# A change to a kernel

A Trainium2 kernel in raw Bass. Each change is traced through the code before it is run; then its result is given, and at the end why.

## The inputs

From the reference program:

~~~python
D_MODEL = 2048
BATCH = 1
SEQ = 256
DEPTH = 2
N_A = DEPTH // 2
N_B = DEPTH - N_A
SSM_WIDTH = D_MODEL
SSM_GROUP = 16
SSM_GROUPS = SSM_WIDTH // SSM_GROUP
SSM_STATE = 64
N_HEADS = 16
N_KV = 4
HPG = N_HEADS // N_KV
HEAD_DIM = D_MODEL // N_HEADS
ATT_WIDTH = N_HEADS * HEAD_DIM
N_BRANCH = 3
CMP_LEN = 32
CMP_STRIDE = 16
SEL_LEN = 64
SEL_TOPK = 16
WINDOW = 512
WIN_QBLOCK = 128
SEL_QCHUNK = 32
SEL_BONUS = 1e3
NEG = -1e30
EPS = 1e-6
DEPTH_2 = 1
GDN_HEADS = 8
GDN_HEAD_DIM = 128
GDN_WIDTH = GDN_HEADS * GDN_HEAD_DIM
GDN_CONV = 4
GDN_CHUNK = 64
MOBA_HEADS = 8
MOBA_HEAD_DIM = 128
MOBA_WIDTH = MOBA_HEADS * MOBA_HEAD_DIM
MOBA_BLOCK = 256
MOBA_TOPK = 3
MOBA_Q_CHUNK = 16
REL_BUCKETS = 32
REL_MAX_DIST = 2048
D_FF = ((8 * D_MODEL // 3 + 255) // 256) * 256
PROJ_SPLITS = (GDN_WIDTH,) * 4 + (GDN_HEADS,) * 2 + (MOBA_WIDTH,) * 3 + (D_MODEL,) * 2
D_PROJ = sum(PROJ_SPLITS)
RMS_EPS = 1e-6
NEG_INF = -1e30
_drawn_inputs = setup_inputs
def setup_inputs(seed=0):
    out = dict(first_inputs(seed))
    for name, value in second_inputs(seed + 1).items():
        if name != "x":
            out[name + "_2"] = value
    return out
def setup_inputs(seed=0):
    import zlib
    import numpy as np
    out = dict(_drawn_inputs(seed))
    spreads = {}
    factors = {'norm_g': 8.0,
     'mod_b': 8.0,
     'ssm_lam_re': 8.0,
     'ssm_b_glu': 8.0,
     'kv_norm_g': 8.0,
     'kv_mod_b': 8.0,
     'cmp_pe': 8.0,
     'cmp_b1': 8.0,
     'cmp_b2': 26.499,
     'q_norm_w_2': 6.084,
     'k_norm_w_2': 5.703}
    for name, (base, spread) in spreads.items():
        noise = np.random.default_rng([zlib.crc32(name.encode()), seed]).standard_normal(out[name].shape)
        drawn = base * np.exp(spread * noise) if base else spread * noise
        out[name] = __import__('jax').numpy.asarray(drawn.astype(out[name].dtype))
    for name, factor in factors.items():
        out[name] = (out[name] * factor).astype(out[name].dtype)
    return out
~~~

## The kernel

This version passes the check below. Parts that the changes do not touch are left out, as marked.

~~~python
import math
from contextlib import ExitStack
import numpy as np
import concourse.bass as bass
import concourse.mybir as mybir
F32 = mybir.dt.float32
ALU = mybir.AluOpType
ACT = mybir.ActivationFunctionType
AX_X = mybir.AxisListType.X
ds = bass.ds
P = 128
T = 256
TT = T // P
D = 2048
KD = D // P
QUARTER = KD // 4
RING = 4
SLOT_COLS = 256
SLOT = KD * SLOT_COLS
G, N, CG = 128, 64, 16
STILES = G * N // P
SBLOCKS = STILES // 4
HEADS, KV, HPG, DH = 16, 4, 4, 128
NCMP, CMP_LEN, CMP_STRIDE = 15, 32, 16
GH, CH = 8, 64
# ... lines 26 to 41 left out
for _name, _n in COLS:
    COL[_name] = (sum(n for _, n in COLS[:len(COL)]), _n)
NCOLS = sum(n for _, n in COLS)
CONSTS = [("ident", 128), ("causal", 256), ("cum", 128), ("same", 128), ("decay_neg", 128),
          ("strict", 64), ("cmp_neg", 30), ("cmp_one", 30), ("iota", 256)]
CON = {}
# ... lines 48 to 64 stand in the diff
LBASE = {n: sum(c for _, c in LATE[:k]) for k, (n, _) in enumerate(LATE)}
LCOUNT = dict(LATE)
LSLOTS = sum(c for _, c in LATE)
EARLY = sum(n for _, n in ORDER)
# ... lines 69 to 71 left out
SPLIT_INDEX = {x: m for m, x in enumerate(SPLITS)}
# ... lines 73 to 75 left out
def build(nc, t):
    ctx = ExitStack()
    with ctx:
        def sb(name, shape):
            return ctx.enter_context(nc.sbuf_tensor(name, shape, F32))
        def sem(name):
            return ctx.enter_context(nc.semaphore(name))
        ring = sb("ring", [P, RING, SLOT])
        xT = sb("xT", [P, KD, T])
        hT = sb("hT", [P, KD, T])
        arena = sb("arena", [P, 6 * 4096])
# ... lines 87 to 93 left out
        w_gate = sb("w_gate", [P, KD, 48])
        w_beta = sb("w_beta", [P, KD, 16])
# ... lines 96 to 100 left out
        mod = sb("mod", [P, 128])
        gain = sb("gain", [P, KD])
        rstd = sb("rstd", [P, T])
        small = sb("small", [P, 328])
        bank = [ctx.enter_context(nc.psum_tensor(f"bank{k}", [P, 512], F32)) for k in range(RING)]
        aux = ctx.enter_context(nc.psum_tensor("aux", [P, 2048], F32))
        def B(k, lo=0, n=4096):
            return arena[:, 4096 * k + lo:4096 * k + lo + n]
        def tiles(ap):
            return ap.rearrange("p (j n) -> p j n", n=T)
        def col(name, lo=0, n=None):
            o, m = COL[name]
            return cols[:, o + lo:o + lo + (m - lo if n is None else n)]
# ... lines 114 to 116 left out
        ident = cst("ident")
        def A(k, lo=0, n=512):
            return aux[:, 512 * k + lo:512 * k + lo + n]
# ... lines 120 to 123 left out
        SH0, SC0, GT0, KSH, KSC, SH1, SC1, GT1 = (mod[:, 16 * k:16 * k + 16] for k in range(8))
        cols_in = sem("cols_in")
        x_in = sem("x_in")
        x_again = sem("x_again")
        params_in = sem("params_in")
        weights_in = [sem(f"weights_in{k}") for k in range(RING)]
        products = sem("products")
        slot_free = [sem(f"slot_free{k}") for k in range(RING)]
        acc_ready = sem("acc_ready")
        acc_used = sem("acc_used")
        c_ready = sem("c_ready")
# ... lines 135 to 141 stand in the diff
        h_ready = sem("h_ready")
        x_ready = sem("x_ready")
        stored = sem("stored")
        def wait_free(eng, n, r):
            eng.wait_ge(slot_free[n % RING], r + n // RING + 1)
        def wait_landed(eng, n, r):
            eng.wait_ge(weights_in[n % RING], 16 * r + 16 * (n // RING + 1))
        def load(sp, n, r, src):
            dst, from_ = src
            wait_free(sp, n, r)
# ... lines 152 to 159 stand in the diff
                    for x, (n, r) in enumerate(mod_slots(name, i, p)):
                        load(sp, n, r, mod_src(i, 2 * PAIRS[name] + 2 * p + x))
# ... lines 162 to 167 left out
        def tiles_of(name, count=SLOT):
            view = t["t_" + name]
            def src(i, k):
                from_ = view[k:k + 1] if isinstance(i, int) and i == 0 else view[ds(4 * i + k, 1)]
                return (lambda slot: slot[:, 0:count]), from_.rearrange("o p n -> (o p) n")
            return src
        def steps(eng, name, body, count=None):
            count = DENSE[name] if count is None else count
            if count // 4 > 1:
                with eng.Fori(0, count // 4) as i:
                    for k in range(4):
                        body(i, k)
            else:
                for k in range(count - count % 4):
                    body(0, k)
            for k in range(count - count % 4, count):
                body(0, k)
# ... lines 185 to 190 stand in the diff
            wait_landed(pe, n, r)
            wait_free(pe, n, r)
            return n % RING
        def dense(pe, name, act, kd=KD, ready=None):
            def body(i, k):
                s = slot_ready(pe, name, i, k)
                w = ring[:, s, :].rearrange("p (j n) -> p j n", n=SLOT_COLS)
                for f in range(2):
                    for j in range(kd):
                        if ready and k == 0 and f == 0 and j % ready[2] == 0:
                            pe.wait_ge(ready[0], ready[1] + j // ready[2] + 1)
                        last = nc.tensor.matmul(bank[s][:, T * f:T * f + T], w[:, j, P * f:P * f + P], act[:, j, :],
                                                start=j == 0, stop=j == kd - 1)
                last.then_inc(products, 1)
            if name not in TURNS:
                steps(pe, name, body)
                return
            pairs = DENSE[name] // 2
            for m in range(DENSE[name]):
                body(m // 4, m % 4)
# ... lines 211 to 216 stand in the diff
            for f in range(2):
                for j in range(KD):
                    if ready and f == 0 and j % QUARTER == 0:
                        pe.wait_ge(ready[0], ready[1] + j // QUARTER + 1)
                    last = nc.tensor.matmul(bank[s][:, T * f:T * f + T], w[:, j, P * f:P * f + P], act[:, j, :],
                                            start=j == 0, stop=j == KD - 1)
            last.then_inc(products, 1)
        def dense_piece(s, act, first, count):
# ... lines 225 to 229 left out
            if first + count == 2 * KD:
                last.then_inc(products, 1)
        def dense_rows(pe, name, act):
            def body(i, k):
# ... lines 234 to 239 left out
                last.then_inc(products, 1)
# ... lines 241 to 244 left out
        def mod_pair(dve, name, i, k):
# ... lines 246 to 260 left out
            for s in (s0, s1):
                nc.vector.nop().then_inc(slot_free[s], 1)
        def mod_columns(pe, name, i, k):
            def column(x, f):
                at = 512 * MOD_BANK[name] + 4 * k + 2 * x + f
                return aux[:, slice(8 * i + at, 8 * i + at + 1) if isinstance(i, int) else ds(8 * i + at, 1)]
            pe.wait_ge(acc_ready, 2 * i + TURNS[name] + k + 1)
            for x in range(2):
                for f in range(2):
                    last = nc.tensor.matmul(column(x, f), ACC[name][:, k % 2, x, P * f:P * f + P], ones[:, 0:1],
                                            start=True, stop=True)
            last.then_inc(acc_used, 1)
# ... lines 273 to 280 left out
            nc.vector.tensor_tensor(mod[:, at:at + 16], A(MOD_BANK[name], 0, 16), col("mod_b", at, 16), ALU.add)
            dve.drain()
        def mod_rows(n, out):
            w = ring[:, n % RING, :].rearrange("p (j n) -> p j n", n=SLOT_COLS)
            for a in range(KD // 4):
                for q in range(4):
                    j = 4 * a + q
                    last = nc.tensor.matmul(out[32 * q:32 * q + 32, :], c_act[:, j:j + 1].to_broadcast([P, 32]), w[:, j, :],
                                            start=a == 0, stop=a == KD // 4 - 1)
            last.then_inc(rows_ready_m, 1)
        def mod_row_columns(stage, dst):
            for f in range(2):
                last = nc.tensor.matmul(dst[:, f:f + 1], stage[:, P * f:P * f + P], sel[:], start=True, stop=True)
            last.then_inc(cols_ready, 1)
# ... lines 295 to 302 left out
        def drain_to(act, name, dst, func=ACT.Copy, scale=1.0):
            def body(i, k):
                s = product_ready(act, name, i, k)
                at = slice(2 * k, 2 * k + 2) if isinstance(i, int) else ds(8 * i + 2 * k, 2)
                nc.scalar.activation(dst[:, at, :], bank[s][:].rearrange("p (f n) -> p f n", f=2), func,
                                     scale=scale).then_inc(slot_free[s], 1)
            steps(act, name, body)
        def wait_drained(eng, name):
            n = BASE[name] + COUNT[name] - 1
            eng.wait_ge(slot_free[n % RING], n // RING + 2)
# ... lines 313 to 341 left out
        SUMS = {"out": 1, "o": 2, "out2": 3}
# ... lines 343 to 403 left out
        GAINED = {"o": B(5), "out2": B(3)}
        gained_ready = sem("gained_ready")
        def pe_ahead(pe, name, w, out):
            x, ready = tiles(GAINED[name]), 8 * (SUMS[name] - 2)
# ... lines 408 to 472 left out
        def dve_rstd(dve, k):
            dve.wait_ge(std_ready, k + 1)
            nc.vector.reciprocal(rstd[:], rstd[:])
            dve.drain()
        def dve_modulated(dve, dst, g, scale, shift, r=None, signal=True):
# ... lines 478 to 539 left out
        def late_load(sp, name, k, count=SLOT):
# ... lines 541 to 546 left out
        def late_stream(sp, name, first=0, last=None):
# ... lines 548 to 556 left out
        def late_plain(pe, name, k, act, first=0, count=None, ready=None, rows=False):
# ... lines 558 to 575 left out
        def late_weights(name, k):
            n, half = LBASE[name] + k, late_half(name)
            return late_raw[n % LRING][:, 0:512 * half].rearrange("p (j a f n) -> p a f j n", a=2, f=2, n=P)
        def late_two_sums(name, k):
            m, half = SPLIT_INDEX[name, k], late_half(name)
# ... lines 581 to 591 left out
        def late_split(pe, name, k, x, t_all, halves, first=0, count=None):
            n, m, half = LBASE[name] + k, SPLIT_INDEX[name, k], late_half(name)
# ... lines 594 to 635 left out
        def dve_sums(dve, name, k, parts=(0, 1)):
# ... lines 637 to 639 left out
            if 0 in parts:
                if m == 0:
                    wait_early(dve, (EARLY + LRING) % RING)
# ... lines 643 to 657 left out
        def dve_join(dve, name, k, to):
            v, n, m = nc.vector, LBASE[name] + k, SPLIT_INDEX[name, k]
            one, two = late_bank(n)
            dst = to.rearrange("p f n -> p (f n)")
# ... lines 662 to 704 left out
        _flat = w_gate[:].rearrange("p j n -> p (j n)")
# ... lines 706 to 708 left out
                    E[:, 1024:2048].rearrange("p (j n) -> p j n", n=P)]
# ... lines 710 to 716 stand in the diff
                             (small[64:128, 0:64], t["log_step"][1:2, :].to_broadcast([64, 64]))):
                sp.dma_start(dst, src).then_inc(cols_in, 16)
            for dst, src in ((con[:, 0:NCON], t["con"]), (xT[:], t["xT"])):
                sp.dma_start(dst, src).then_inc(x_in, 16)
# ... lines 721 to 728 stand in the diff
                sp.dma_start(dst, src).then_inc(params_in, 16)
        def act_start(act):
            for k in range(RING):
                act.nop().then_inc(slot_free[k], 1)
            act.wait_ge(cols_in, 48)
            nc.scalar.activation(c_act[:], col("c"), ACT.Silu).then_inc(c_ready, 1)
        def dve_start(dve):
            nc.vector.memset(ones[:], 1.0)
            nc.vector.memset(eps[:], EPS)
            dve.wait_ge(x_in, 32)
# ... lines 739 to 800 stand in the diff
        dt, mag, turns, c_re, c_im = (small[:, 64 * k:64 * k + 64] for k in range(5))
# ... lines 802 to 810 left out
        bT_ready = sem("bT_ready")
        bT_kept = sem("bT_kept")
# ... lines 813 to 823 left out
        k0_ready = sem("k0_ready")
# ... lines 825 to 834 left out
        def dve_ssm_params(dve):
# ... lines 836 to 885 left out
            v.tensor_tensor(t4, t3, c_im, ALU.mult)
            v.tensor_tensor(t5, t2, c_re, ALU.mult)
            dve.drain()
            v.tensor_tensor(t6, t0, t1, ALU.subtract)
            v.tensor_tensor(t7, t4, t5, ALU.add)
# ... lines 891 to 897 stand in the diff
                v.tensor_tensor(g(re), g(x_re), bc(a_re, 2 * CG), ALU.mult)
# ... lines 899 to 904 stand in the diff
                dve.drain()
                v.tensor_tensor(im, im, tmp, ALU.add)
# ... lines 907 to 923 stand in the diff
                    last = nc.tensor.matmul(A(2 + m, 32 * b, 32)[32 * k:32 * k + 32, :], BB[2 + m][:, at], c[:, at],
                                            start=True, stop=True)
# ... lines 926 to 933 stand in the diff
            dve.drain()
# ... lines 935 to 940 left out
        def act_trig(act, b):
# ... lines 942 to 950 left out
            nc.scalar.activation(COS[b % 2], COS[b % 2], ACT.Copy, scale=-2.0, bias=1.0).then_inc(trig_ready, 1)
# ... lines 952 to 959 left out
        def act_ssm(act):
            def finish(b):
                act.wait_ge(ysum_ready, b + 1)
                nc.scalar.activation(u_all[:, b, :], u_all[:, b, :], ACT.Gelu_apprx_tanh).then_inc(y_kept, 1)
            for b in range(SBLOCKS):
# ... lines 965 to 968 left out
                if b % 2:
                    i, k, n, m, row, turn = z_place(b)
# ... lines 971 to 978 stand in the diff
            nc.scalar.activation(B(1), B(1), ACT.Silu).then_inc(z_kept, 1)
        def pe_ssm(pe):
# ... lines 981 to 990 left out
            def outputs(b):
# ... lines 992 to 1000 left out
                for m, (c, z, r) in enumerate(((CA_RE, zc, 0), (CA_RE, zs, 1), (CA_IM, zs, 0), (CA_IM, zc, 1))):
                    for k in range(4):
                        rows, at = slice(32 * k, 32 * k + 32), 32 * (4 * b + k)
                        nc.tensor.matmul(y[rows, 1:P], c[:, at:at + 32], z[:, k, r, 0:P - 1], start=False, stop=m == 3)
                for m, (c, z, r) in enumerate(((C_RE, zc, 0), (C_RE, zs, 1), (C_IM, zs, 0), (C_IM, zc, 1))):
                    for k in range(4):
# ... lines 1007 to 1013 stand in the diff
                    outputs(b - 1)
                if b + 1 < SBLOCKS:
# ... lines 1016 to 1020 left out
                if b % 2 == 0:
                    if m:
                        old, old_turn = row_place(m - 1)
                        wait_free(pe, old + RING, old_turn)
# ... lines 1025 to 1029 left out
            wait_free(pe, row + RING, turn)
            mod_row_columns(rstd[:], z_rows[:, 256 + 14:256 + 16])
        def dve_turns(dve, b):
            dve.wait_ge(turns_ready, b + 1)
            nc.vector.tensor_scalar(ROUNDED, PH, ROUND, ROUND, ALU.add, ALU.subtract).then_inc(rounded, 1)
        def dve_ssm(dve):
# ... lines 1036 to 1040 left out
            v.nop().then_inc(bu_used, 1)
            dve_turns(dve, 1)
            for b in range(SBLOCKS):
# ... lines 1044 to 1048 left out
                dve.wait_ge(frac_ready, min(b + 2, SBLOCKS))
# ... lines 1050 to 1067 left out
                v.tensor_tensor(zc[:, :, 0, :], z[:, :, 0, :], co3, ALU.mult)
                v.scalar_tensor_tensor(zc[:, :, 1, :], z[:, :, 1, :], -1.0, co3, ALU.mult, ALU.mult)
# ... lines 1070 to 1076 stand in the diff
        def pool_ssm(pool):
            g = nc.gpsimd
            def turns_of(b):
# ... lines 1080 to 1086 left out
                g.tensor_tensor(PH, PH, ROUNDED, ALU.subtract).then_inc(frac_ready, 1)
            pool.wait_ge(angle_ready, 1)
            pool.wait_ge(x_in, 32)
            pool.wait_ge(h_ready, 4)
# ... lines 1091 to 1100 left out
        def act_glu(act):
            s_all = tiles(B(2))
            def body(i, k):
# ... lines 1104 to 1110 left out
                last.then_inc(slot_free[s], 1)
            steps(act, "glu", body)
        def dve_glu(dve):
            for s in range(DENSE["glu"]):
# ... lines 1115 to 1120 left out
                dve.wait_ge(slot_free[n % RING], r + n // RING + 2)
# ... lines 1122 to 1124 left out
        def pool_glu(pool):
            pool.wait_ge(y_kept, SBLOCKS)
# ... lines 1127 to 1138 left out
        vg = W[:, 1024:1536].rearrange("p (b t n) -> p b t n", b=2, t=TT)
        vcg = W[0:NCMP, 1536:1664]
# ... lines 1141 to 1147 stand in the diff
        vc_kept = sem("vc_kept")
        gates_ready = sem("gates_ready")
# ... lines 1150 to 1170 left out
        def act_kv(act):
            drain_to(act, "kv", tiles(B(4)))
            def body(i, k):
                s = product_ready(act, "kvrow", i, k)
                nc.scalar.copy(v_row[:, k // 2, :, SLOT_COLS * (k % 2):SLOT_COLS * (k % 2) + SLOT_COLS],
                               bank[s][:].rearrange("p (t n) -> p t n", t=TT)).then_inc(slot_free[s], 1)
            steps(act, "kvrow", body)
        def dve_cmp_in(dve):
            wait_drained(dve, "kv")
# ... lines 1180 to 1185 left out
        def pe_cmp(pe):
            pe.wait_ge(cmp_ready, 1)
            for k in range(2):
# ... lines 1189 to 1194 left out
                last.then_inc(products, 1)
# ... lines 1196 to 1201 left out
        def act_cmp(act):
            for k in range(2):
                s = product_ready(act, "cmp", 0, k)
                nc.scalar.activation(hid[:, k, :], bank[s][:, 0:60], ACT.Gelu_apprx_tanh,
                                     bias=col("cmp_b1", k, 1)).then_inc(hid_act, 1)
                act.wait_ge(hid_act, k + 1)
                act.nop().then_inc(slot_free[s], 1)
            act.wait_ge(cmp_out, 1)
            nc.scalar.activation(kcT, A(1, 0, 60), ACT.Identity, bias=col("cmp_b2", 0, 1)).then_inc(kc_kept, 1)
        def dve_cmp(dve):
            dve.wait_ge(cmp_out, 1)
            nc.vector.tensor_tensor(vcr.rearrange("p (h d) -> p h d", h=KV),
# ... lines 1214 to 1219 stand in the diff
                    last = nc.tensor.matmul(A(3, T, T)[32 * q:32 * q + 32, :], w_gate[:, k, first:first + 32], hT[:, k, :],
# ... lines 1221 to 1230 left out
        def act_gates_raw(act):
            act.wait_ge(gates_summed, 1)
            nc.scalar.copy(gate_rows, A(3, T, T)).then_inc(gates_raw, 1)
# ... lines 1234 to 1244 left out
        def dve_zc(dve):
            nc.vector.tensor_tensor(gate_fold, ident[:, 0:64], ident[:, 64:128], ALU.add).then_inc(folds_ready, 1)
# ... lines 1247 to 1709 left out
        def sp_solve(sp):
# ... lines 1711 to 1717 left out
            src = Ls.rearrange("h c j i -> (h c) (j i)")
            for c in range(4):
                dst = arena[:, 5 * 4096:6 * 4096]
                dst = bass.AP(tensor=dst.tensor, offset=dst[c:c + 1].offset, ap=[[dst.ap[0][0] * 4, 32], [1, 4096]])
# ... lines 1722 to 1837 left out
        def dve_scan(dve):
# ... lines 1839 to 1843 left out
            for h in range(GH):
                dve.wait_ge(h2_staged, h + 1)
                dve.wait_ge(rows_ready, h + 1)
                for f in range(TT):
                    r = slice(P * f, P * f + P)
                    v.tensor_scalar(kbg[:, r], A(0, P * f, P), scal[:, f:f + 1], None, ALU.mult)
                    for c in range(2):
                        half = slice(CH * c, CH * c + CH)
# ... lines 1852 to 1912 left out
        def dve_norms(dve):
# ... lines 1914 to 1922 left out
            for s in range(2):
# ... lines 1924 to 1930 left out
                v.scalar_tensor_tensor(r, r, (q_scaled, col("k_norm"))[s], aux[:], ALU.mult, ALU.mult).then_inc(norm_used, 1)
# ... lines 1932 to 1935 left out
            v.scalar_tensor_tensor(x, x, col("o_norm"), aux[:], ALU.mult, ALU.mult).then_inc(norm_used, 1)
# ... lines 1937 to 1949 left out
        rel_ready = sem("rel_ready")
# ... lines 1951 to 1959 stand in the diff
            sp.wait_ge(head_done, GH + 1)
# ... lines 1961 to 1967 left out
        def sp_bias(sp):
            sp.wait_ge(rel_out, 32)
            sp.wait_ge(norm_sums, 1)
            R = t["scratch_R"]
            sp.dma_start(B(2, 3072, 2 * P), t["flips"]).then_inc(bias_in, 16)
            for f, first, n in ((0, 0, P), (1, P, T)):
                src = bass.AP(tensor=R.tensor, offset=P - P * f, ap=[[1, P], [512, GH], [1, n]])
                sp.dma_start(bias[:, :, first:first + n], src).then_inc(bias_in, 16)
# ... lines 1976 to 1981 left out
        def act_bias(act):
            act.wait_ge(rel_ready, 1)
            nc.scalar.copy(by_dist[0], A(3, 0, T)[0:GH])
            nc.scalar.copy(by_dist[1], A(3, T, T)[0:GH]).then_inc(rel_kept, 1)
        def act_qkb(act):
            act.wait_ge(conv_ready, 6)
            for name, dst in (("qb", tiles(B(0, 0, 2048))), ("kb", tiles(B(0, 2048, 2048)))):
                for s in range(LCOUNT[name]):
                    late_drain(act, name, s, two_tiles(dst, s))
            for s in range(LCOUNT["vb"]):
                if s == 3:
                    act_bias(act)
                late_drain(act, "vb", s, vb_row[:, :, SLOT_COLS * s:SLOT_COLS * s + SLOT_COLS])
# ... lines 1995 to 2004 left out
        def act_moba(act):
            for u, (g, f) in enumerate(MB):
# ... lines 2007 to 2010 left out
                nc.scalar.copy(mPT[:, 0:512 * (f + 1)], aux[:, 1024:1024 + 512 * (f + 1)]).then_inc(pT_kept, 1)
# ... lines 2012 to 2113 left out
        HALF = KD // 2
        PAIRED = KF // 2
        CHUNKS = [(0, HALF), (HALF, HALF), (2 * HALF, PAIRED - 2 * HALF)]
# ... lines 2117 to 2142 left out
        def weights(n, half=HALF):
            return ffn_slot[n % FRING][:, 0:4 * half * P].rearrange("p (j a f n) -> p a f j n", a=2, f=2, n=P)
        def sums(n, half=HALF):
            return [x[:, 0:half * P].rearrange("p (j n) -> p j n", n=P) for x in combo[n % 2]]
        def sp_ffn(sp):
            def load(n, from_, half=HALF):
                sp.dma_start(ffn_slot[n % FRING][:, 0:4 * half * P], from_).then_inc(f_in[n % FRING], 16)
# ... lines 2150 to 2160 left out
            with sp.Fori(0, LOOPS_DOWN) as i:
                for r in range(6):
                    first, half = CHUNKS[r % 3]
# ... lines 2164 to 2166 left out
        def pe_products(n, pair, half, x, halves, begins=True, ends=True):
# ... lines 2168 to 2178 left out
        def pe_ffn(pe):
# ... lines 2180 to 2193 left out
            with pe.Fori(0, LOOPS_DOWN) as i:
                for r in range(6):
                    m, c = r // 3, r % 3
                    first, half = CHUNKS[c]
# ... lines 2198 to 2222 left out
        def dve_combos(dve, n, landed, used, half=HALF):
# ... lines 2224 to 2307 left out
        @block.sync
# ... lines 2309 to 2319 stand in the diff
            stream(sp, "kvrow", tiles_of("kvrow"))
            stream(sp, "cmp", tiles_of("cmp"))
            stream_mixed(sp, "q", tiles_of("q"), mod_tiles)
# ... lines 2323 to 2339 left out
            for q in range(4):
                at = slice(QUARTER * q, QUARTER * q + QUARTER)
                sp.wait_ge(x_ready, 1 + 3 * 8 + QUARTER // 2 * (q + 1))
                sp.dma_start(t["out"][:, at, :], xT[:, at, :]).then_inc(stored, 16)
            sp.wait_ge(stored, 16 * 4)
        @block.tensor
# ... lines 2346 to 2352 stand in the diff
            pe_residual(pe, "out", tiles(B(2)), (glu_ready, 0, 2))
            dense(pe, "kv", tiles(B(0)), ready=(h_ready, 4, QUARTER))
            dense_rows(pe, "kvrow", tiles(B(0)))
            pe_cmp(pe)
            dense(pe, "q", hT, ready=(h_ready, 8, QUARTER))
# ... lines 2358 to 2364 left out
            for s in range(LCOUNT["gdn"]):
# ... lines 2366 to 2369 left out
                if s == AHEAD - 1:
                    pe.wait_ge(h_ready, 16)
# ... lines 2372 to 2420 left out
        def _(act):
            act_start(act)
# ... lines 2423 to 2430 stand in the diff
            act_kv(act)
            act_cmp(act)
            drain_to(act, "q", q_all, ACT.Copy, SCALE)
# ... lines 2434 to 2479 left out
        def _(pool):
# ... lines 2481 to 2486 left out
        def _(dve):
            dve_start(dve)
# ... lines 2489 to 2503 stand in the diff
            dve_cmp(dve)
# ... lines 2505 to 2507 left out
            nc.vector.tensor_tensor(gain[:], col("final_g"), col("mix_g"), ALU.mult)
# ... lines 2509 to 2561 left out
def ring_tiles(x, w_qg, w_in, kv):
    def cut(w):
        return w.reshape(-1, P, w.shape[1] // SLOT_COLS, SLOT_COLS).transpose(2, 1, 0, 3).reshape(w.shape[1] // SLOT_COLS, P, -1)
    def part(w, first, name):
        return cut(w[:, first:first + SLOT_COLS * (COUNT | LCOUNT)[name]])
    z_first = D + 48
# ... lines 2568 to 2574 stand in the diff
        "q": cut(w_qg[:, 0:D]), "zc": part(w_qg, z_first, "zc"),
        "zs": zs.reshape(2, 4, 2, P, SLOT).swapaxes(0, 1).reshape(16, P, SLOT),
        "o": cut(x["nsa_w_o"][0]), "gdn": part(w_in, 0, "gdn"), "za": part(w_in, 3072, "za"),
        "qb": part(w_in, 4112, "qb"), "kb": part(w_in, 4112 + D // 2, "kb"), "vb": part(w_in, 6160, "vb"),
        "ga": part(w_in, 7184, "ga"), "gb": part(w_in, 9232, "gb"), "gb2": part(w_in, 9232 + D // 2, "gb2"),
# ... lines 2580 to 2583 left out
def lay_out(x):
# ... lines 2585 to 2602 left out
    kv = x["w_kv"].reshape(D, 6, 512)[:, [0, 1, 2, 4, 3, 5]].reshape(D, 3072)
# ... lines 2604 to 2622 left out
    out |= {"t_" + n: w for n, w in ring_tiles(x, w_qg, w_in, kv).items()}
# ... lines 2624 to 2639 left out
~~~

## The check

Each version is built for the chip and then run in the instruction-level simulator with its race detector on. The run must end, and the outputs must be finite and agree with the reference within bounds. A version can fail by a data race, a semaphore race, a deadlock, NaN or inf, wrong values, a read of memory that it has not written, or a refusal by the build. The simulator fills memory that was never written with NaN and refuses most reads of bytes that still belong to an earlier tile.

## Change 1, to the kernel above

~~~diff
--- before.py
+++ after.py
@@ -48,17 +48,18 @@
 for _name, _n in CONSTS:
     CON[_name] = (sum(n for _, n in CONSTS[:len(CON)]), _n)
 NCON = sum(n for _, n in CONSTS)
-ORDER = [("mod0", 16), ("u", 16), ("z", 16), ("glu", 16), ("out", 16), ("kv", 16), ("kvrow", 4),
+ORDER = [("mod0", 20), ("u", 8), ("z", 16), ("glu", 16), ("out", 16), ("kv", 16), ("kvrow", 4),
          ("cmp", 2), ("q", 16)]
 BASE = {}
 for _name, _n in ORDER:
     BASE[_name] = sum(n for _, n in ORDER[:len(BASE)])
 COUNT = dict(ORDER)
 MIXED = ("u", "z", "glu", "out", "kv", "q")
-DENSE = {n: 0 if n == "mod0" else c // 2 if n in MIXED else c for n, c in ORDER}
+DENSE = {n: 0 if n == "mod0" else 8 if n == "u" else c // 2 if n in MIXED else c for n, c in ORDER}
 PBASE = {n: sum(DENSE[m] for m, _ in ORDER[:k]) for k, (n, _) in enumerate(ORDER)}
 PAIRS = {"mod0": 0} | {n: 8 + 4 * k for k, n in enumerate(MIXED)}
 ROWS = ("mod0", "z")
+MOD0 = 16
 LATE = [("zc", 8), ("zs", 16), ("o", 8), ("gdn", 12), ("za", 4), ("qb", 4), ("kb", 4), ("vb", 4),
         ("ga", 8), ("gb", 4), ("gb2", 4), ("bra", 8), ("brb", 8), ("out2", 8)]
 LRING = 3
@@ -135,7 +136,6 @@
         sel_ready = sem("sel_ready")
         rows_ready_m = sem("rows_ready_m")
         cols_ready = sem("cols_ready")
-        mod_ready = sem("mod_ready")
         sq_ready = sem("sq_ready")
         ms_ready = sem("ms_ready")
         std_ready = sem("std_ready")
@@ -152,8 +152,39 @@
             sp.dma_start(dst(ring[:, n % RING, :]), from_).then_inc(weights_in[n % RING], 16)
         def stream(sp, name, src):
             steps(sp, name, lambda i, k: load(sp, BASE[name] + k, i, src(i, k)), COUNT[name])
-        def stream_mod0(sp, src):
-            steps(sp, "mod0", lambda i, k: load(sp, BASE["mod0"] + k, i, src(i, k)), COUNT["mod0"])
+        def mod0_slot(m):
+            q, x = m // QUARTER, m % QUARTER
+            return 5 * q + x, 8 * (x // 2) + 2 * q + x % 2
+        def whole(name, k):
+            return (lambda slot: slot[:, 0:SLOT]), t["t_" + name][k]
+        def stream_mod0(sp):
+            for q in range(4):
+                for m in range(QUARTER * q, QUARTER * q + QUARTER):
+                    n, tile = mod0_slot(m)
+                    load(sp, n, 0, whole("mod", tile))
+                load(sp, 5 * q + 4, 0, whole("uk", q))
+        U_ROOMS = [arena[:, 4096:8192], xT[:].rearrange("p j n -> p (j n)")]
+        u_in = [sem(f"u_in{q}") for q in range(2)]
+        u_drained = sem("u_drained")
+        def sp_u_rest(sp):
+            def dense_load(m):
+                if m == 0:
+                    sp.wait_ge(k0_ready, 1)
+                elif m == 1:
+                    sp.wait_ge(h_ready, 4)
+                else:
+                    sp.wait_ge(products, 4 + m - 1)
+                sp.dma_start(U_ROOMS[m % 2], t["t_u"][m]).then_inc(u_in[m % 2], 16)
+            def pair_load(p):
+                for x, (n, r) in enumerate(mod_slots("u", p // 2, p % 2)):
+                    load(sp, n, r, whole("mod", 2 * PAIRS["u"] + 2 * p + x))
+            dense_load(0)
+            pair_load(0)
+            dense_load(1)
+            pair_load(1)
+            for p in (2, 3):
+                dense_load(p)
+                pair_load(p)
         def stream_mixed(sp, name, src, mod_src):
             with sp.Fori(0, COUNT[name] // 8) as i:
                 def rows(p):
@@ -185,6 +216,8 @@
         def place(name, i, k):
             return (BASE[name] + 4 * (k // 2) + 3 * (k % 2), 2 * i) if name in MIXED else (BASE[name] + k, i)
         def mod_slots(name, i, k):
+            if name == "u":
+                return [(BASE[name] + 2 * k + x, i) for x in range(2)]
             return [(BASE[name] + 4 * k + (2 - x if name == "q" else 1 + x), 2 * i) for x in range(2)]
         def slot_ready(pe, name, i, k):
             n, r = place(name, i, k)
@@ -211,6 +244,38 @@
                 if m % 2 == 0 and m:
                     mod_columns(pe, name, (m // 2 - 1) // 2, (m // 2 - 1) % 2)
             mod_columns(pe, name, (pairs - 1) // 2, (pairs - 1) % 2)
+        def pe_u_slice(pe, q):
+            n = 5 * q + 4
+            wait_landed(pe, n, 0)
+            pe.wait_ge(h_ready, q + 1)
+            w = ring[:, n % RING, :].rearrange("p (j n) -> p j n", j=QUARTER)
+            for o in range(8):
+                for j in range(QUARTER):
+                    last = nc.tensor.matmul(bank[o // 2][:, T * (o % 2):T * (o % 2) + T], w[:, j, P * o:P * o + P],
+                                            hT[:, QUARTER * q + j, :], start=q == 0 and j == 0 and o % 2 == 0,
+                                            stop=q == 3 and j == QUARTER - 1 and o % 2 == 1)
+                if q == 3 and o % 2:
+                    last.then_inc(products, 1)
+            pe.nop().then_inc(slot_free[n % RING], 1)
+        def pe_u_rest(pe):
+            for m in range(4):
+                pe.wait_ge(u_in[m % 2], 16 * (m // 2 + 1))
+                pe.wait_ge(u_drained, m + 1)
+                w = U_ROOMS[m % 2].rearrange("p (j n) -> p j n", n=SLOT_COLS)
+                for f in range(2):
+                    for j in range(KD):
+                        last = nc.tensor.matmul(bank[m][:, T * f:T * f + T], w[:, j, P * f:P * f + P], hT[:, j, :],
+                                                start=j == 0, stop=j == KD - 1)
+                last.then_inc(products, 1)
+                if m:
+                    mod_columns(pe, "u", (m - 1) // 2, (m - 1) % 2)
+            mod_columns(pe, "u", 1, 1)
+        def act_u(act, first):
+            for m in range(first, first + 4):
+                act.wait_ge(products, m + 1)
+                act.wait_ge(params_in, 16 * N_PARAMS)
+                nc.scalar.activation(u_all[:, 2 * m:2 * m + 2, :], bank[m % 4][:].rearrange("p (f n) -> p f n", f=2),
+                                     ACT.Copy).then_inc(u_drained, 1)
         def dense_slot(pe, name, i, k, act, ready=None):
             s = slot_ready(pe, name, i, k)
             w = ring[:, s, :].rearrange("p (j n) -> p j n", n=SLOT_COLS)
@@ -710,7 +775,7 @@
         bra_halves = four(hT[:].rearrange("p j n -> p (j n)")[:, 0:2048], 4)
         brb_halves = four(hT[:].rearrange("p j n -> p (j n)")[:, 2048:4096], 4)
         ZC_H, O_H, H_H, H_H3, BRA_H, BRB_H, OUT2_H = range(1, 8)
-        N_PARAMS = 5
+        N_PARAMS = 4
         def sp_start(sp):
             for dst, src in ((cols[:], t["cols"]),
                              (small[0:64, 0:64], t["log_step"][0:1, :].to_broadcast([64, 64])),
@@ -721,8 +786,7 @@
             for dst, name in ((RAW_RE, "b_re"), (RAW_IM, "b_im"), (C_RE, "ssm_c_re"), (C_IM, "ssm_c_im")):
                 sp.dma_start(dst, t[name]).then_inc(ssm_in, 16)
         def sp_params(sp):
-            for dst, src in ((w_gate[:].rearrange("p j n -> p (j n)"), t["w_gate"]),
-                             (w_beta[:].rearrange("p j n -> p (j n)"), t["w_beta"]),
+            for dst, src in ((w_beta[:].rearrange("p j n -> p (j n)"), t["w_beta"]),
                              (cmp_w2[:], t["cmp_w2"].rearrange("k a b -> a k b")),
                              (cmp_b2r, t["cmp_b2v"].to_broadcast([NCMP, P])),
                              (gdn_rows[:], t["gdn_rows"].to_broadcast([P, 16]))):
@@ -739,62 +803,68 @@
             nc.vector.reduce_sum(sel[:], ident.rearrange("p (a b) -> p a b", b=32)[:, :, 0], AX_X).then_inc(sel_ready, 1)
             dve.drain().then_inc(x_ready, 1)
         ROW_STAGE = [W[:, SLOT_COLS * k:SLOT_COLS * k + SLOT_COLS] for k in range(2)]
-        FIRST_TURNED = 8
+        TURNED = (1, 2)
+        MOD_ROWS = A(1, T, T)
         def pe_mod0(pe):
             pe.nop().then_inc(acc_used, 2)
             pe.wait_ge(c_ready, 1)
             pe.wait_ge(sel_ready, 1)
-            for n in range(COUNT["mod0"]):
-                if n > 1:
-                    wait_free(pe, n + RING - 2, 0)
-                wait_landed(pe, n, 0)
-                mod_rows(n, bank[n % 2][:, 0:SLOT_COLS])
-                if n:
-                    wait_free(pe, n + RING - 1, 0)
-                    mod_row_columns(ROW_STAGE[(n - 1) % 2], A(1, 2 * n - 2, 2))
-                if n >= FIRST_TURNED:
-                    for b in range(2):
-                        pe_transposed(pe, 2 * (n - FIRST_TURNED) + b)
-            wait_free(pe, n + RING, 0)
-            mod_row_columns(ROW_STAGE[n % 2], A(1, 2 * n, 2))
-            pe.wait_ge(bT_kept, SBLOCKS)
+            def columns(m):
+                n, tile = mod0_slot(m)
+                wait_free(pe, n + RING, 0)
+                mod_row_columns(ROW_STAGE[m % 2], A(1, 2 * tile, 2))
+            for q in range(4):
+                for m in range(QUARTER * q, QUARTER * q + QUARTER):
+                    n, _ = mod0_slot(m)
+                    if m:
+                        wait_free(pe, mod0_slot(m - 1)[0] + RING, 0)
+                    wait_landed(pe, n, 0)
+                    mod_rows(n, MOD_ROWS)
+                    if m % QUARTER:
+                        columns(m - 1)
+                columns(m)
+                if q in TURNED:
+                    for b in range(8):
+                        pe_transposed(pe, 8 * TURNED.index(q) + b)
+                pe_u_slice(pe, q)
+            pe.wait_ge(bT_kept, 2 * SBLOCKS)
         def act_mod0(act):
-            for n in range(COUNT["mod0"]):
-                if n > 1:
-                    act.wait_ge(cols_ready, n - 1)
-                act.wait_ge(rows_ready_m, n + 1)
-                nc.scalar.copy(ROW_STAGE[n % 2], bank[n % 2][:, 0:SLOT_COLS]).then_inc(slot_free[n % RING], 1)
-                if n >= FIRST_TURNED:
-                    for b in range(2):
-                        act_transposed(act, 2 * (n - FIRST_TURNED) + b)
-        def dve_mod0_bias(dve):
-            dve.wait_ge(cols_ready, COUNT["mod0"])
-            nc.vector.tensor_tensor(mod[:, 0:32], A(1, 0, 32), col("mod_b", 0, 32), ALU.add)
-            dve.drain()
-        def dve_norm0(dve):
-            nc.vector.scalar_tensor_tensor(gain[:], SC0, 1.0, col("norm_g", 0, 16), ALU.add, ALU.mult)
+            for q in range(4):
+                for m in range(QUARTER * q, QUARTER * q + QUARTER):
+                    if m > 1:
+                        act.wait_ge(cols_ready, m - 1)
+                    act.wait_ge(rows_ready_m, m + 1)
+                    nc.scalar.copy(ROW_STAGE[m % 2], MOD_ROWS).then_inc(slot_free[mod0_slot(m)[0] % RING], 1)
+                if q in TURNED:
+                    for b in range(8):
+                        act_transposed(act, 8 * TURNED.index(q) + b)
+        def dve_norm0(dve, q):
+            first = QUARTER * q
+            at = slice(first, first + QUARTER)
+            dve.wait_ge(cols_ready, QUARTER * q + QUARTER)
+            nc.vector.tensor_tensor(SH0[:, at], A(1, first, QUARTER), col("mod_b", first, QUARTER), ALU.add)
+            nc.vector.tensor_tensor(SC0[:, at], A(1, 16 + first, QUARTER), col("mod_b", 16 + first, QUARTER), ALU.add)
+            dve.drain()
+            nc.vector.scalar_tensor_tensor(gain[:, at], SC0[:, at], 1.0, col("norm_g", first, QUARTER), ALU.add, ALU.mult)
             x4 = xT[:].rearrange("p j (c s) -> p j s c", s=2)
             h4 = hT[:].rearrange("p j (s c) -> p j s c", s=2)
             r4 = rstd[:].rearrange("p (o c s) -> p o s c", o=1, s=2).to_broadcast([P, QUARTER, 2, P])
-            for q in range(4):
-                at = slice(QUARTER * q, QUARTER * q + QUARTER)
-                nc.vector.tensor_tensor(h4[:, at], x4[:, at], r4, ALU.mult)
-                dve.drain()
-                for j in range(QUARTER * q, QUARTER * q + QUARTER):
-                    last = nc.vector.tensor_scalar(hT[:, j, :], hT[:, j, :], gain[:, j:j + 1], SH0[:, j:j + 1],
-                                                   ALU.mult, ALU.add)
-                last.then_inc(h_ready, 1)
+            nc.vector.tensor_tensor(h4[:, at], x4[:, at], r4, ALU.mult)
+            dve.drain()
+            for j in range(first, first + QUARTER):
+                last = nc.vector.tensor_scalar(hT[:, j, :], hT[:, j, :], gain[:, j:j + 1], SH0[:, j:j + 1],
+                                               ALU.mult, ALU.add)
+            last.then_inc(h_ready, 1)
             dve.drain()
         u_all, z_all = tiles(B(0)), tiles(B(1))
-        hflat = hT[:].rearrange("p j n -> p (j n)")
         xflat = xT[:].rearrange("p j n -> p (j n)")
-        RAW_RE, RAW_IM = hflat[:, 0:2048], hflat[:, 2048:4096]
+        RAW_RE, RAW_IM = B(3, 0, 2048), B(3, 2048, 2048)
         BB = [arena[:, 2048 * k:2048 * k + 2048] for k in range(4)]
         BT = arena[:, 2 * 4096:4 * 4096].rearrange("p (b n) -> p b n", n=512)
         C_RE, C_IM, CA_RE, CA_IM = (arena[:, 4 * 4096 + 2048 * k:4 * 4096 + 2048 * k + 2048] for k in range(4))
         Z = [xflat[:, 1024 * k:1024 * k + 1024] for k in range(2)]
         MS, ZC = xflat[:, 2048:3072], xflat[:, 3072:4096]
-        ROUNDED = MS[:, 0:512]
+        ROUNDED = w_gate[:].rearrange("p j n -> p (j n)")[:, 0:512]
         ZS, K0, PH = E[:, 0:1024], E[:, 1024:1536], E[:, 1536:2048]
         NSIN = [W[:, 1024 * k:1024 * k + 512] for k in range(2)]
         COS = [W[:, 1024 * k + 512:1024 * k + 1024] for k in range(2)]
@@ -891,7 +961,7 @@
             dve.drain()
         def dve_ssm_matrices(dve):
             v = nc.vector
-            def scaled(re, im, x_re, x_im, a_re, a_im):
+            def scaled(re, im, x_re, x_im, a_re, a_im, between=None):
                 def g(x):
                     return x.rearrange("p (a n) -> p a n", n=2 * CG)
                 tmp = E[:]
@@ -899,6 +969,8 @@
                 v.tensor_tensor(g(tmp), g(x_im), bc(a_im, 2 * CG), ALU.mult)
                 v.tensor_tensor(g(im), g(x_im), bc(a_re, 2 * CG), ALU.mult)
                 dve.drain()
+                if between:
+                    between()
                 v.tensor_tensor(re, re, tmp, ALU.subtract)
                 dve.drain()
                 v.tensor_tensor(g(tmp), g(x_re), bc(a_im, 2 * CG), ALU.mult)
@@ -907,17 +979,19 @@
                 dve.drain()
             dve.wait_ge(ssm_in, 64)
             scaled(BB[0], BB[1], RAW_RE, RAW_IM, t6, t7)
-            scaled(BB[2], BB[3], RAW_RE, RAW_IM, c_re, c_im)
+            dve_rstd(dve, 0)
+            scaled(BB[2], BB[3], RAW_RE, RAW_IM, c_re, c_im, lambda: dve_norm0(dve, 0))
             v.nop().then_inc(bb_ready, 1)
             scaled(CA_RE, CA_IM, C_RE, C_IM, t3, t2)
         def pe_transposed(pe, b):
             pe.wait_ge(bb_ready, 1)
-            if b > 1:
-                pe.wait_ge(bT_kept, b - 1)
             at = slice(P * b, P * b + P)
-            for m in range(4):
-                last = nc.tensor.transpose(bank[2 + b % 2][:, P * m:P * m + P], BB[m][:, at], ident)
-            last.then_inc(bT_ready, 1)
+            for half in range(2):
+                if b:
+                    pe.wait_ge(bT_kept, 2 * b + half - 1)
+                for m in range(2):
+                    last = nc.tensor.transpose(A(0, T * half + P * m, P), BB[2 * half + m][:, at], ident)
+                last.then_inc(bT_ready, 1)
             for m, c in ((0, C_RE), (1, C_IM)):
                 for k in range(4):
                     at = slice(32 * (4 * b + k), 32 * (4 * b + k) + 32)
@@ -926,8 +1000,9 @@
             if b == SBLOCKS - 1:
                 last.then_inc(k0_ready, 1)
         def act_transposed(act, b):
-            act.wait_ge(bT_ready, b + 1)
-            nc.scalar.copy(BT[:, b, :], bank[2 + b % 2][:]).then_inc(bT_kept, 1)
+            for half in range(2):
+                act.wait_ge(bT_ready, 2 * b + half + 1)
+                nc.scalar.copy(BT[:, b, T * half:T * half + T], A(0, T * half, T)).then_inc(bT_kept, 1)
         def dve_k0(dve):
             dve.wait_ge(k0_ready, 1)
             nc.vector.tensor_copy(K0, A(2))
@@ -971,8 +1046,8 @@
                     s = product_ready(act, "z", i, k)
                     nc.scalar.copy(z_all[:, 2 * m:2 * m + 2, :],
                                    bank[s][:].rearrange("p (f n) -> p f n", f=2)).then_inc(slot_free[s], 1)
-                    act.wait_ge(rows_ready_m, COUNT["mod0"] + m + 1)
-                    act.wait_ge(cols_ready, COUNT["mod0"] + m)
+                    act.wait_ge(rows_ready_m, MOD0 + m + 1)
+                    act.wait_ge(cols_ready, MOD0 + m)
                     nc.scalar.copy(rstd[:], z_rows[:, 0:SLOT_COLS]).then_inc(slot_free[row % RING], 1)
             finish(SBLOCKS - 1)
             act.drain()
@@ -1007,7 +1082,7 @@
                         rows, at = slice(32 * k, 32 * k + 32), 32 * (4 * b + k)
                         last = nc.tensor.matmul(y[rows, P:2 * P], c[:, at:at + 32], z[:, k, r, :], start=m == 0, stop=m == 3)
                 last.then_inc(y_ready, 1)
-            wait_drained(pe, "u")
+            pe.wait_ge(u_drained, 8)
             inputs(0)
             for b in range(SBLOCKS):
                 if b:
@@ -1070,7 +1145,7 @@
                 dve.drain().then_inc(turned, 1)
             finish(SBLOCKS - 1)
         def dve_z_bias(dve):
-            dve.wait_ge(cols_ready, COUNT["mod0"] + 8)
+            dve.wait_ge(cols_ready, MOD0 + 8)
             at = 4 * PAIRS["z"]
             nc.vector.tensor_tensor(mod[:, at:at + 16], z_rows[:, 256:272], col("mod_b", at, 16), ALU.add)
             dve.drain()
@@ -1141,7 +1216,6 @@
         SS, PP, PT = B(5, 1024, 1024), B(5, 2048, 1024), B(5, 3072, 1024)
         mx, rc = small[:, 96:100], small[:, 100:104]
         cmp_ready = sem("cmp_ready")
-        hid_ready = sem("hid_ready")
         hid_act = sem("hid_act")
         cmp_out = sem("cmp_out")
         kc_kept = sem("kc_kept")
@@ -1214,6 +1288,7 @@
                                     A(2)[0:NCMP].rearrange("p (h d) -> p h d", h=KV),
                                     rep(cmp_b2r, KV), ALU.add).then_inc(vc_kept, 1)
         def pe_gates(pe):
+            pe.wait_ge(x_again, 32)
             for j in range(KD // 2):
                 for q in range(4):
                     k, first = j + KD // 2 * (q // 2), 16 * (q % 2)
@@ -1951,9 +2026,7 @@
         rel_kept = sem("rel_kept")
         rel_out = sem("rel_out")
         bias_in = sem("bias_in")
-        bias_ready = sem("bias_ready")
         qkb_ready = sem("qkb_ready")
-        yb_ready = sem("yb_ready")
         mix_ready = sem("mix_ready")
         mSS, mPP, mPT = W[:, 0:1024], W[:, 1024:2048], E[:, 0:1024]
         def sp_rel(sp):
@@ -2309,11 +2382,13 @@
         def _(sp):
             sp_start(sp)
             mod_tiles = tiles_of("mod")
-            stream_mod0(sp, mod_tiles)
+            stream_mod0(sp)
+            sp_u_rest(sp)
             sp_params(sp)
-            for name in ("u", "z", "glu"):
+            for name in ("z", "glu"):
                 stream_mixed(sp, name, tiles_of(name), mod_tiles)
             sp.wait_ge(y_kept, SBLOCKS)
+            sp.dma_start(w_gate[:].rearrange("p j n -> p (j n)"), t["w_gate"]).then_inc(x_again, 16)
             sp.dma_start(xT[:], t["xT"]).then_inc(x_again, 16)
             for name in ("out", "kv"):
                 stream_mixed(sp, name, tiles_of(name), mod_tiles)
@@ -2346,7 +2421,7 @@
         def _(pe):
             pe_mean_square(pe, B(2))
             pe_mod0(pe)
-            dense(pe, "u", hT, ready=(h_ready, 0, QUARTER))
+            pe_u_rest(pe)
             pe_ssm(pe)
             pe.wait_ge(y_kept, SBLOCKS)
             dense(pe, "glu", u_all)
@@ -2423,8 +2498,9 @@
             act_ssm_params(act)
             act_mean_square(act, B(2))
             act_mod0(act)
+            act_u(act, 0)
             act_trig(act, 0)
-            drain_to(act, "u", u_all)
+            act_u(act, 4)
             act_ssm(act)
             act_glu(act)
             act_residual(act, "out", tiles(B(3)), 1)
@@ -2489,15 +2565,15 @@
             dve_ssm_params(dve)
             dve.wait_ge(c_ready, 1)
             dve_ssm_matrices(dve)
-            dve_rstd(dve, 0)
+            for q in (1, 2):
+                dve_norm0(dve, q)
             dve_k0(dve)
-            dve_mod0_bias(dve)
-            dve_norm0(dve)
+            dve_norm0(dve, 3)
             dve_turns(dve, 0)
             dve_mods(dve, "u")
             dve_ssm(dve)
             dve_glu(dve)
-            dve.wait_ge(x_again, 16)
+            dve.wait_ge(x_again, 32)
             dve_residual(dve, "out", tiles(B(3)), GT0)
             dve_norm1(dve)
             dve_cmp_in(dve)
@@ -2568,7 +2644,8 @@
     zs = cut(w_qg[:, z_first + D:z_first + 3 * D])
     return {
         "mod": cut(np.concatenate([x["mod_w"][0], x["kv_mod_w"], x["mod_w"][1]], 1)),
-        "u": cut(x["ssm_w_in"][0][:, 0:D]), "z": cut(x["ssm_w_in"][0][:, D:2 * D]),
+        "uk": x["ssm_w_in"][0][:, 0:D // 2].reshape(4, 4, P, D // 2).transpose(0, 2, 1, 3).reshape(4, P, -1),
+        "u": cut(x["ssm_w_in"][0][:, D // 2:D]), "z": cut(x["ssm_w_in"][0][:, D:2 * D]),
         "glu": cut(x["ssm_w_glu"][0]), "out": cut(x["ssm_w_out"][0]),
         "kv": cut(kv[:, 0:D]), "kvrow": part(kv, D, "kvrow"),
         "cmp": x["cmp_w1"].reshape(2, CMP_LEN, P, P).transpose(0, 2, 1, 3).reshape(2, P, -1),
~~~

### Trace

1. Hunks in order.
 - Tables: `mod0` takes 20 ring turns and `u` 8. DENSE["u"] stays 8 and `MOD0 = 16`.
 - `mod_ready` is dropped.
 - New SP code: `stream_mod0` interleaves four mod tiles with one `uk` slice per quarter. `sp_u_rest` loads dense tiles into B(1) and xT, and mod pairs into the ring. New semaphores are `u_in` and `u_drained`.
 - `mod_slots` gets a `u` case.
 - New `pe_u_slice`, `pe_u_rest` and `act_u` use bank0..3, `products`, `u_drained` and `params_in`.
 - `N_PARAMS` goes from 5 to 4, and w_gate leaves `sp_params`.
 - mod0 is rewritten: rows in A(1,256..511), columns in A(1,0..31), norm0 by quarters. RAW moves to B(3) and ROUNDED to w_gate.
 - `scaled` gains `between`. Transposes move to A(0) in halves, with two `bT_kept` counts per block.
 - The z counts use MOD0, `pe_ssm` waits `u_drained` 8, and `pe_gates` waits `x_again` 32.
 - Unused semaphores go. The engine programs are reordered, and the host adds `uk`.

2. Ring turns. `mod0_slot(m)` gives n = 0..3, 5..8, 10..13, 15..18, and the slices are 4, 9, 14, 19. `load` waits `slot_free[n % 4] >= n // 4 + 1`. Slot 0 starts at 1 from `act_start`; ACT's copy of n=0 gives 2, so n=4 loads; the slice's release gives 3, so n=8 loads. The `u` pairs use n=20..23 with r=0 and 1, eight turns. z then begins at 28, again a multiple of 4. The counts agree.

3. Accumulation in `pe_u_slice`. At q=0 the start falls on o even, j=0, and clears the bank's bits. The odd o then overwrites columns 256..511, because the Trainium skill's PSUM page says a write without the first flag overwrites where the bit is clear. q=1..3 add. No other printed code writes bank0..3 during mod0, since rows and transposes moved to aux. The sums hold, and `products` reaches 4 at q=3.

4. Is a slice's ring slot released too early? The line is `pe.nop().then_inc(slot_free[n % RING], 1)`, directly after the matmuls with no drain or wait. The PSUM page states that a nop on the sequencer waits only for dispatch of earlier instructions, not their completion. The load of n=8 into slot 0 may therefore start while the last matmuls of slice n=4 read that slot. By contrast `act_cmp` waits `hid_act` before its nop. This is a possible race on ring bytes, kept for ranking.

5. Bank 1 of aux. For m=1, PE issues `mod_rows` into A(1,256,256), then `columns(0)` into A(1,2*tile,2). ACT's copy of row 1 waits only `rows_ready_m >= 2`; for m=2 it also waits `cols_ready >= 1`. So inside a quarter `columns(m - 1)` and ACT's read of row m are unordered, in the same bank and quadrants. The same page calls that pairing a collision whatever the columns. The z stage orders it with `cols_ready >= MOD0 + m`. A(0) has the same shape: PE fills one half while ACT may read the other. These are possible bank conflicts, dependent on timing.

6. DVE order up to h_ready. `dve_rstd(0)` and `norm0(0)` come inside the matrices, before `bb_ready`. Slice 0 on PE needs only h_ready 1, and norm0(0) needs cols_ready 4, which needs tiles 0..3. At q=1 the transposes wait `bb_ready`, which follows norm0(0). norm0(1) and norm0(2) come before `dve_k0`; k0_ready comes in q=2's transposes, before slice 2. norm0(3) needs cols_ready 16. There is no cycle in this part.

7. Memory moves. BB[2..3] lie in B(1), and dense tile 0 lands there after `k0_ready`, which sits on a matmul after every transpose. Tile 1 overwrites xT after h_ready 4, the end of norm0's reads. RAW in B(3) is overwritten by BT for b >= 8, which is after `bb_ready`. w_gate as ROUNDED is written by DVE before Pool reads it under `rounded`, and is reloaded after y_kept. These stand.

8. The dense remainder, run by hand. `sp_u_rest` issues tile 0, pair 0, tile 1, pair 1. For m=2 it executes `sp.wait_ge(products, 4 + m - 1)`, which is products >= 5. The slices supply exactly 4. The fifth comes from `pe_u_rest` at m=0, which first executes `pe.wait_ge(u_drained, m + 1)`, that is u_drained >= 1.

9. Who supplies u_drained 1? `act_u(act, 0)` at m=0 waits `products >= 1`, which is met, and then `act.wait_ge(params_in, 16 * N_PARAMS)`, that is 64. Who raises `params_in`? `sp_params` does, with `sp.dma_start(dst, src).then_inc(params_in, 16)` for its four printed entries, 4 x 16 = 64. The other printed loads raise `cols_in`, `x_in`, `ssm_in`, ring semaphores or `u_in`.

10. Where is `sp_params` called? The SP program reads `stream_mod0(sp)`, `sp_u_rest(sp)`, `sp_params(sp)`. SP follows its own program order, so none of the four parameter loads is issued while SP stands at products >= 5. The ring closes: SP waits for PE's fifth product, PE waits for ACT's first drain, ACT waits for params_in 64, and params_in waits for SP. params_in is still 0 there. In the earlier order `sp_params` came before the streams of `u`, so nothing in it depended on u's products.

11. Can another path break the ring? The only printed increment of `u_drained` is in `act_u`, and its parameter wait stands before the first copy. `products` gets no other increment before `pe_u_rest`, because `pe_ssm` follows it on PE. The pair loads cannot help. Nothing depends on timing.

12. Weighing. The parameter cycle holds on every schedule, so the run cannot end. The bare nop and the shared aux banks are met earlier in time, but depend on whether accesses overlap or how the detector treats them. A report of one of those first is the main alternative. The forecast is a deadlock among SP, PE and ACT at the first drain of u.

Verdict before the run: it deadlocks (chance of passing: 3 in 100).

### Result

The version failed with a data race.

~~~text
PsumBankConflict: PSUM bank conflict (core 0): Activation READ(aux) and the earlier PE WRITE(aux) both use PSUM bank 5, partitions 0-31, and nothing orders them: the earlier instruction is PE instruction #50 and engine Activation is only synchronized with PE instructions through #48.
Prior Instruction I-963 :  PE Matmult out=[dt.float32@aux_set+513:[[2048, 128], [1, 1]]] in=[dt.float32@sel_set:[[1, 128], [1, 1]], dt.float32@W_set+128:[[2048, 128], [1, 128]]] start_tensor_calc=True stop_tensor_calc=True tile_size=(128, 128) tile_position=(0, 0)  update:S[cols_ready]++1
Current Instruction I-10634 : ACT TensorCopy wait:S[rows_ready_m]>=2 out=[dt.float32@W_set+256:[[2048, 128], [1, 256]]] in=[dt.float32@aux_set+768:[[2048, 128], [1, 256]]]  update:S[slot_free1]++1
Prior Instruction Traceback:
  File 
~~~

## Trying a fix

Step 5 found it: bank 5 is aux bank 1, PE #50 is `columns(0)`, and ACT's copy of row 1 has only `rows_ready_m` 2. Its A(0) twin, step 4's bare nop and step 10's cycle also need mending; the copy must count `columns(m - 1)`.

~~~diff
--- before.py
+++ after.py
@@ -257,5 +257,9 @@
                 if q == 3 and o % 2:
                     last.then_inc(products, 1)
-            pe.nop().then_inc(slot_free[n % RING], 1)
+            if q < 3:
+                last.then_inc(slot_free[n % RING], 1)
+            else:
+                pe.wait_ge(products, 4)
+                pe.nop().then_inc(slot_free[n % RING], 1)
         def pe_u_rest(pe):
             for m in range(4):
@@ -832,6 +836,6 @@
             for q in range(4):
                 for m in range(QUARTER * q, QUARTER * q + QUARTER):
-                    if m > 1:
-                        act.wait_ge(cols_ready, m - 1)
+                    if m:
+                        act.wait_ge(cols_ready, m)
                     act.wait_ge(rows_ready_m, m + 1)
                     nc.scalar.copy(ROW_STAGE[m % 2], MOD_ROWS).then_inc(slot_free[mod0_slot(m)[0] % RING], 1)
@@ -988,6 +992,6 @@
             at = slice(P * b, P * b + P)
             for half in range(2):
-                if b:
-                    pe.wait_ge(bT_kept, 2 * b + half - 1)
+                if b or half:
+                    pe.wait_ge(bT_kept, 2 * b + half)
                 for m in range(2):
                     last = nc.tensor.transpose(A(0, T * half + P * m, P), BB[2 * half + m][:, at], ident)
@@ -2384,6 +2388,6 @@
             mod_tiles = tiles_of("mod")
             stream_mod0(sp)
+            sp_params(sp)
             sp_u_rest(sp)
-            sp_params(sp)
             for name in ("z", "glu"):
                 stream_mixed(sp, name, tiles_of(name), mod_tiles)
~~~

Each row copy now follows `columns(m - 1)`, and each transposed half follows the copy of the half before it. Neither wait closes a cycle: of ACT's row copies `columns(m - 1)` needs only those up to m - 1, and the copy of a half needs only transposes that PE has already issued. Slots are released on finished matmuls, and the parameters no longer wait for product 5. The risk lies in left-out lines: buffers that may share B(1), xT or w_gate, and the body of `dve_mods`. A pass is somewhat more likely than not. Chance of passing: 62 in 100.

The patched version passed the check.

The run confirms that the four edits together pass; the patched version was not run on a chip. The order of row copies cures the reported fault. It gives up the overlap of `columns(m - 1)` with ACT's copy of row m; the edit to the transposes gives up that of filling one half of A(0) while the other is copied. The edits to the transposes, the slot release and the place of `sp_params(sp)` were not tested alone, so this run does not show that any of them is necessary; that the place of `sp_params(sp)` had to change follows from the printed waits.

## Why change 1 failed

The deciding rule is in the Trainium skill's PSUM page and in the message: two engines on one bank and quadrant must be ordered, whatever the columns. Before the change the rows lay in `bank[n % 2]`, apart from the columns in aux, so the same late column matmuls met no read of their bank. On a chip an overlap raises `PSUM_COLLISION` and mostly gives the reader wrong data; whether this pair overlaps there was not run.

The trace in hindsight. Step 12 went wrong. Step 5 had the reported pair and the missing order. It then called the conflict "dependent on timing", and step 12 put it below the deadlock. Step 12 left open whether the detector needs an actual overlap, although the check runs with the race detector on and fails a version by a data race. Row 1 also comes long before `sp.wait_ge(products, 4 + m - 1)`, so the conflict had to be met first. Step 9's list of the other printed loads is also incomplete, since printed loads raise `x_again`, `bias_in` and `f_in` too; none of them raises `params_in`, so its conclusion stands. Step 6's "tiles 0..3" is wrong as well: `mod0_slot` puts mod tiles 0, 1, 8 and 9 in ring turns 0..3, and `cols_ready` 4 needs those four; the order that step 6 draws from it is unchanged.

The other faults named were not run in isolation, and the patched version has none of them. The parameter cycle of steps 8 to 11 follows from the printed order, and the patched version calls `sp_params(sp)` ahead of `sp_u_rest(sp)`. The early nop of step 4 gives way to an increment on the last matmul, and for the last slice to a nop behind PE's own wait for `products` 4. The halves of A(0) in step 5 now take turns under `bT_kept`.

To carry over. When a change moves one engine's PSUM output into a bank where another result also lands, check every write issued after the increment that the reader waits for. An unordered pair of accesses by two engines in one bank and quadrant is reported without a timed overlap, so rank it by when it is reached.
